# A change to a kernel

A Trainium2 kernel in raw Bass. Each change is traced through the code before it is run; then its result is given, and at the end why.

## The inputs

From the reference program:

~~~python
D_MODEL = 1024
BATCH = 1
SEQ = 1024
DEPTH = 1
DEC_BATCH = 8
DEC_SEQ = 1
PAST_LEN = 2048
PAGE_SIZE = 128
MIX_W = D_MODEL
ATTN_W = MIX_W // 2
POOL_W = MIX_W - ATTN_W
HEAD_DIM = 64
N_HEADS = ATTN_W // (2 * HEAD_DIM)
V_DIM = 2 * HEAD_DIM
IN_COLS = 3 * ATTN_W + POOL_W
POOL_WINDOWS = (2, 4, 8, 16)
N_POOL_GROUPS = len(POOL_WINDOWS)
POOL_GW = POOL_W // N_POOL_GROUPS
POOL_BUF = max(POOL_WINDOWS) - 1
ROPE_THETA = 10000.0
Q_BLOCK = 128
N_EXPERTS = 64
TOP_K = 8
N_EXPERT_GROUPS = 8
TOPK_GROUPS = 4
EXPERT_DIM = 256
SHARED_DIM = 256
ROUTED_SCALE = 2.5
MOE_BLOCK = 128
EPS = 1e-6
kernel_name = "hybrid_diffattn_pool_moe_step"
~~~

The reference program's inputs, by name, type and shape:

~~~text
x_prompt: float32 [1, 1024, 1024]
x_sample: float32 [8, 1, 1024]
c_prompt: float32 [1, 1024]
c_sample: float32 [8, 1024]
cache_k: float32 [1, 160, 128, 4, 128]
cache_v: float32 [1, 160, 128, 4, 128]
state_pool: float32 [1, 8, 15, 512]
page_table: int32 [8, 16]
ada_w: float32 [1, 1024, 6144]
ada_b: float32 [1, 6144]
pre_mix_g: float32 [1, 1024]
post_mix_g: float32 [1, 1024]
pre_ffn_g: float32 [1, 1024]
post_ffn_g: float32 [1, 1024]
w_in: float32 [1, 1024, 2048]
w_out: float32 [1, 1024, 1024]
lambda_q1: float32 [1, 64]
lambda_k1: float32 [1, 64]
lambda_q2: float32 [1, 64]
lambda_k2: float32 [1, 64]
subln_g: float32 [1, 128]
pool_w: float32 [1, 4, 128, 128]
pool_scale: float32 [1, 512]
router_w: float32 [1, 1024, 64]
router_bias: float32 [1, 64]
expert_w_gate: float32 [1, 64, 1024, 256]
expert_w_up: float32 [1, 64, 1024, 256]
expert_w_down: float32 [1, 64, 256, 1024]
shared_w_gate: float32 [1, 1024, 256]
shared_w_up: float32 [1, 1024, 256]
shared_w_down: float32 [1, 256, 1024]
~~~

## The kernel

This version passes the check below. Parts that the changes do not touch are left out, as marked.

~~~python
import math
from contextlib import ExitStack, contextmanager
import numpy as np
import concourse.bass as bass
from concourse import mybir
F32 = mybir.dt.float32
F32R = mybir.dt.float32r
I32 = mybir.dt.int32
U32 = mybir.dt.uint32
ALU = mybir.AluOpType
ACT = mybir.ActivationFunctionType
AX_X = mybir.AxisListType.X
RED = bass.bass_isa.ReduceOp
P = 128
D = 1024
KC = D // P
SEQ = 1024
NT = SEQ // P
# ... lines 19 to 39 left out
NTOK = SEQ + NS
# ... lines 41 to 49 left out
MODS = 6
# ... lines 51 to 65 left out
    half = HD // 2
# ... lines 67 to 118 left out
        self.eng, self.sem, self.base, self.n = eng, sem, 0, 0
# ... lines 120 to 133 left out
def build(nc, ins, outs):
    (x_prompt, x_sample, c_prompt, c_sample, cache_k, cache_v, state_pool, page_table, ada_w, ada_b,
# ... lines 136 to 140 left out
    with ctx:
        ctx.enter_context(nc.allow_non_contiguous_dma(reason="small tables"))
        base = nc.sbuf_base + (-nc.sbuf_base) % 64
        def place(name, kb, shape, dt=F32):
            return nc.alloc_sbuf_tensor_at(name, shape, dt, offset=base + int(kb * 1024))
        used = []
        def sem(name, keep=False):
            s = nc.alloc_semaphore(name)
            if not keep:
                used.append(s)
            return s
# ... lines 152 to 157 left out
        ps = ctx.enter_context(nc.psum_tensor("ps", [P, 8, 512], F32))
# ... lines 159 to 163 left out
        x1_d = dram("x1_d", (NTOK, D))
        h2_d = dram("h2_d", (NTOK, D))
# ... lines 166 to 175 left out
        mods = place("mods", 17, [P, MODS, D])
# ... lines 177 to 181 left out
        B1, A1, G1, B2, A2, G2 = range(MODS)
# ... lines 183 to 198 left out
        gain_of = {A1: (pre_mix_g, 1.0), G1: (post_mix_g, 0.0), A2: (pre_ffn_g, 1.0), G2: (post_ffn_g, 0.0)}
# ... lines 200 to 235 left out
        x_in = [sem(f"x_in{j}") for j in range(2)]
# ... lines 237 to 265 left out
        with nc.Block() as block:
            @block.sync
            def _(sp):
# ... lines 269 to 272 left out
                def load_x(n):
                    src = x_prompt[0][(n - 1) * P:n * P, :] if n else x_sample.rearrange("b s d -> (b s) d")
                    wait(sp, h_made, max(n - 1, 2) if n >= 2 else 0)
                    sp.dma_start(xb[n % 2][0:P if n else NS, :], src).then_inc(x_in[n % 2], 16)
# ... lines 277 to 310 left out
                load_x(1)
                load_ada(2)
                load_ada(3)
                load_x(0)
# ... lines 315 to 324 left out
                load_x(2)
# ... lines 326 to 340 left out
                load_x(3)
                for n in range(1, NT + 1):
                    load_keys(read_by(n - 1) + (4 if n > 1 else 0), read_by(n - 1) + AHEAD + 4 if n > 1 else 4)
                    if n + 3 <= NT:
                        load_x(n + 3)
# ... lines 346 to 353 left out
                    if n == 6:
                        sp.wait_ge(mod_out, 64 * (MODS - 2))
                        sp.dma_start(mods[:, 2:, :].rearrange("p m d -> p (m d)"), mod_d[NS, 2 * D:].partition_broadcast(P)
# ... lines 357 to 374 left out
            def _(act):
# ... lines 376 to 404 left out
                def ada_copy(n, bank):
# ... lines 406 to 411 left out
                    act.activation(ae[:, n % 2, :], ps[0:AROWS, bank, 0:P], ACT.Copy).then_inc(ada_here, 1)
# ... lines 413 to 443 left out
                for m in (A1, B1):
                    act.activation(mods[:, m, :], ps[:, 2 * m:2 * m + 2, :].rearrange("p b n -> p (b n)"), ACT.Copy
# ... lines 446 to 469 left out
            def _(pe):
                def ada(n, bank, col):
                    pe.wait_ge(ada_in[ada_buf(n)], 16 * (ada_turn(n) + 1))
                    for k in range(KC):
                        for g in range(4):
                            m = pe.matmul(ps[32 * g:32 * g + NS + 1, bank, col:col + P], cT[:, k, 0:NS + 1],
                                          adaw[ada_buf(n)][:, k, g * P:(g + 1) * P], start=(k == 0), stop=(k == KC - 1))
                    m.then_inc(ada_mm, 1)
                def spread(m, row, rows, bank, done):
                    pe.wait_ge(folded, m + 1)
                    for j in range(2):
                        for g in range(4):
                            last = pe.matmul(ps[0:rows, bank + j, g * P:(g + 1) * P],
# ... lines 483 to 505 left out
                def project(n, bank, col, free, done=None):
# ... lines 507 to 509 left out
                    for k in range(KC):
                        m = pe.matmul(ps[:, bank, :], hT[:, k, :], w_in_sb[:, k, col * AW:(col + 1) * AW],
# ... lines 512 to 603 left out
            def _(dve):
# ... lines 605 to 621 left out
                def squares(n, rows):
                    a = 4 * (n % 2)
                    x = xb[n % 2][0:rows, :]
                    dve.wait_ge(x_in[n % 2], 16 * (n // 2 + 1))
# ... lines 626 to 711 left out
                modulate(1, P, mods[:, A1, :], mods[:, B1, :])
# ... lines 713 to 717 left out
                modulate(2, P, mods[:, A1, :], mods[:, B1, :])
# ... lines 719 to 727 left out
                for n in range(1, NT + 1):
                    if 1 < n < NT:
                        modulate(n + 1, P, mods[:, A1, :], mods[:, B1, :])
# ... lines 731 to 733 left out
                    key_sums(read_by(n - 1), early_end)
                    if n == 1:
                        pooled(0, NS)
                    rope(n, P)
                    if 2 <= n <= 5:
                        fold(n)
                    key_sums(early_end, read_by(n))
                    pooled(n, P)
        free_semaphores()
        NI = NT * NH
        V_RING, V_FIRST, V_STEP = 7, 3, 11
        W_STEPS = 4
        def pages_of(s):
            return range(max(0, (s - V_FIRST) * V_STEP), max(0, min(NS * NPG, (s - V_FIRST + 1) * V_STEP)))
        def closed_in(s):
            return [p // NPG for p in pages_of(s) if p % NPG == NPG - 1]
        dead = at["cos"][0] * 4 / 1024
        h2T = place("h2T", dead, [P, KC, P])
        q_h = [place(f"q_h{j}", dead + 4 + 2 * j, [P, NH, P]) for j in range(2)]
        junk = place("junk", dead + 8, [P, 512])
        junk_o = place("junk_o", 15.25, [P, P])
        msr = place("msr", dead + 10, [P, KC, NS])
        msh = place("msh", dead + 10.25, [P, KC, NS], F32R)
        assert dead + 10.5 <= at["iota_e"][0] * 4 / 1024
        msl = place("msl", 14.125, [P, KC, NS], F32R)
        h2Ts = place("h2Ts", 14.125, [P, KC, NS])
        t3 = place("t3", 17, [P, D])
        m_sb = place("m_sb", 21, [P, D])
        ex2 = [[place(f"ex2_{j}{m}", 73 + 8 * j + 4 * m, [P, SEQ]) for m in range(2)] for j in range(2)]
        wtsT = [place(f"wtsT{j}", 89 + 4 * j, [P, NT, P]) for j in range(2)]
        wtmp = place("wtmp", 94.5, [P, NS, NPG + 1, NH])
        vring = [place(f"vring{j}", 97 + 2 * j, [P, AW]) for j in range(V_RING)]
        vsn = place("vsn", 111, [NS, AW])
        lg = place("lg", 113, [P, NT + 1, NE])
        rw = place("rw", 115.25, [P, KC, NE])
        wV = place("wV", 117.25, [P, NS, NPG + 1, NH])
        o_h = place("o_h", 119.5, [P, NH, P])
        mixp = place("mixp", 121.5, [P, NH, P])
        mix_hi = place("mix_hi", 123.5, [P, KC, P], F32R)
        mix_lo = place("mix_lo", 127.5, [P, KC, P], F32R)
        x1b = place("x1b", 131.5, [P, D])
        VROWS = 32 * 3 + NH
        dec = place("dec", 135.5, [VROWS, AW])
        dm = place("dm", 137.5, [P, 4, NS * HM])
        s2 = [place(f"s2{j}", 138.5 + 0.03125 * j, [P, 8]) for j in range(4)]
        so = place("so", 138.625, [P, 12])
        s3 = place("s3", 138.6875, [P, 12])
        sS = place("sS", 138.75, [NS * NH, 12])
        w_raw = place("w_raw", 139, [P, KC, D])
# ... lines 783 to 788 stand in the diff
        mS = place("mS", 101, [NS, D])
        xS = place("xS", 105, [NS, D])
        gS = place("gS", 109, [NS, D])
        s_gu = place("s_gu", 41, [P, 2, KC * F])
        s_dn = place("s_dn", 57, [P, FC, D])
        rbias = place("rbias", 207.125, [P, NE])
        sw_in, rb_in = sem("sw_in", keep=True), sem("rb_in", keep=True)
        w_here = [sem(f"w_here{j}") for j in range(2)]
        w_hi_made, w_lo_made = sem("w_hi_made"), sem("w_lo_made")
        rw_in, vsn_in = sem("rw_in"), sem("vsn_in")
        q_in = [sem(f"attn_q_in{j}") for j in range(2)]
        v_in = [sem(f"v_in{j}") for j in range(V_RING)]
        v_used, dec_mm, dec_here, dec_out = sem("v_used"), sem("dec_mm"), sem("dec_here"), sem("dec_out")
        dmax, gmax, sc_sub, sc_exp, dsum, gsum, wv_made, dve2 = (
            sem("dmax"), sem("gmax"), sem("sc_sub"), sem("sc_exp"), sem("dsum"), sem("gsum"), sem("wv_made"), sem("dve2"))
        s_done = [sem(f"s_done{m}") for m in range(2)]
        nmax_here = [sem(f"nmax_here{m}") for m in range(2)]
        exp_done = [sem(f"exp_done{m}") for m in range(2)]
        w_made, wt_tr, wt_here, pv_done, o_here, o_sq, o_scaled, oT_tr = (
            sem("w_made"), sem("wt_tr"), sem("wt_here"), sem("pv_done"), sem("o_here"), sem("o_sq"), sem("o_scaled"), sem("oT_tr"))
        mixp_in, hi_pool, lo_pool, hi_att, lo_att = (
            sem("mixp_in"), sem("hi_pool"), sem("lo_pool"), sem("hi_att"), sem("lo_att"))
        m_mm, m_here, ss_m, t_made, x_in, x1_made, ss_x, t2_made, h2_made = (
            sem("m_mm"), sem("m_here"), sem("ss_m"), sem("t_made"), sem("attn_x_in"), sem("x1_made"), sem("ss_x"), sem("t2_made"),
            sem("h2_made"))
        h2_tr, h2T_here, r_mm, lg_here = sem("h2_tr"), sem("h2T_here"), sem("r_mm"), sem("lg_here")
        x1_out, h2_out, h2T_out, v_out = sem("x1_out"), sem("h2_out"), sem("h2T_out"), sem("attn_v_out")
        lg_zero = sem("lg_zero")
        o_root, m_root, x_root, m_bias, x_bias, samp_sq, samp_root = (
            sem("o_root"), sem("m_root"), sem("x_root"), sem("m_bias"), sem("x_bias"), sem("samp_sq"), sem("samp_root"))
        od_in, od_made, od_tr, od_here, mpS_in, msh_made, msl_made = (
            sem("od_in"), sem("od_made"), sem("od_tr"), sem("od_here"), sem("mpS_in"), sem("msh_made"), sem("msl_made"))
        mS_mm, mS_here, aS_in, gS_in, bS_in, xS_in, tS_made, x1S_made, h2S_made = (
            sem("mS_mm"), sem("mS_here"), sem("aS_in"), sem("gS_in"), sem("bS_in"), sem("xS_in"), sem("tS_made"),
            sem("x1S_made"), sem("h2S_made"))
        h2S_tr, h2S_here, rS_mm, lgS_here, samp_out = (
            sem("h2S_tr"), sem("h2S_here"), sem("rS_mm"), sem("lgS_here"), sem("samp_out"))
        with nc.Block() as block:
            @block.sync
            def _(sp):
                def load_q(i):
                    if i >= 2:
                        sp.wait_ge(s_done[0], NH * (i - 1))
                        sp.wait_ge(s_done[1], NH * (i - 1))
                    sp.dma_start(q_h[i % 2][:, :, :], qT_d[:, :, i * P:(i + 1) * P].rearrange("h p t -> p h t")
                                 ).then_inc(q_in[i % 2], 16)
                def load_pooled(i):
                    if i:
# ... lines 837 to 852 stand in the diff
                def load_values(p):
                    page = sp.value_load(tbl[0:1, p:p + 1], min_val=0, max_val=cache_v.shape[1] - 1)
                    vals, = addressed(sp, cv[bass.ds(page, 1)].rearrange("o p d -> p (o d)"))
                    if p >= V_RING:
                        sp.wait_ge(v_used, p - V_RING + 1)
                    sp.dma_start(vring[p % V_RING][:, :], vals).then_inc(v_in[p % V_RING], 16)
                load_q(0)
                wv = w_out[0].rearrange("(c p) n -> p c n", p=P)
                for j in range(2):
                    sp.dma_start(w_raw[:, 4 * j:4 * j + 4, :], wv[:, 4 * j:4 * j + 4, :]).then_inc(w_here[j], 16)
                load_q(1)
                load_pooled(0)
                load_x(0)
                sp.dma_start(vsn[:, :], samp_d[:, 2, :]).then_inc(vsn_in, 16)
                sp.dma_start(rw[:, :, :], router_w[0].rearrange("(p k) e -> p k e", k=KC)).then_inc(rw_in, 16)
                for p in range(V_RING):
                    load_values(p)
                for s in range(NI):
                    i, k = s // NH, s % NH
                    for p in pages_of(s):
                        if p + V_RING < NS * NPG:
                            load_values(p + V_RING)
                    if s == 15:
                        sp.dma_start(v_prompt[0, 0].rearrange("(n p) h d -> p n (h d)", p=P), v_all[:, :, :]).then_inc(v_out, 16)
                        sp.wait_ge(dec_out, 16 * NS)
                        for seq in range(NS):
                            sp.dma_start(od_part[seq * NH:(seq + 1) * NH, :, :],
                                         dec_d[seq].rearrange("(q r) (g d) -> (r g) q d", q=4, g=NH)[0:NH * NH:NH + 1, :, :]
                                         ).then_inc(od_in, 16)
                        sp.dma_start(msr[:, NH:, :], mix_d[0, :, NH:, 0:NS]).then_inc(mpS_in, 16)
                        sp.dma_start(xS[:, :], x_sample.rearrange("b s d -> (b s) d")).then_inc(xS_in, 16)
                        sp.dma_start(gS[:, :], mod_d[0:NS, G1 * D:(G1 + 1) * D]).then_inc(gS_in, 16)
                        sp.dma_start(aS[:, :], mod_d[0:NS, A2 * D:(A2 + 1) * D]).then_inc(aS_in, 16)
                    if k == 0 and i >= 1:
                        if i + 1 < NT:
                            load_q(i + 1)
                        load_pooled(i)
                        if i >= 4:
                            store_h2T(i - 4)
                        if i >= 3:
                            load_x(i - 2)
                    if k == 1 and i >= 3:
                        store_h2(i - 3)
                    if k == 2 and i >= 2:
                        store_x1(i - 2)
                    if s == 29:
                        sp.wait_ge(tS_made, 1)
                        sp.dma_start(gS[:, :], mod_d[0:NS, B2 * D:(B2 + 1) * D]).then_inc(bS_in, 16)
                        sp.wait_ge(x1S_made, 1)
                        sp.dma_start(x1_d[SEQ:NTOK, :], xS[:, :]).then_inc(samp_out, 16)
                store_h2T(NT - 4)
                load_x(NT - 2)
                sp.dma_start(rbias[:, :], router_bias[0].partition_broadcast(P)).then_inc(rb_in, 16)
                for m in range(2):
# ... lines 907 to 912 stand in the diff
                store_h2(NT - 3)
                sp.wait_ge(h2S_made, 1)
# ... lines 915 to 921 stand in the diff
                store_h2T(NT - 2)
                store_x1(NT - 1)
                store_h2(NT - 1)
                store_h2T(NT - 1)
                sp.wait_ge(samp_out, 48)
                sp.wait_ge(v_out, 16)
                sp.wait_ge(x1_out, 16 * NT)
                sp.wait_ge(h2_out, 16 * NT)
                sp.wait_ge(h2T_out, 16 * NT)
            @block.gpsimd
            def _(pool):
                def bias_m(i):
                    pool.wait_ge(ss_m, 2 * i + 2)
                    pool.tensor_scalar(s3[:, 2:3], s3[:, 1:2], 1.0 / D, EPS, ALU.mult, ALU.add).then_inc(m_bias, 1)
                def bias_x(i):
                    pool.wait_ge(ss_x, 2 * i + 2)
                    pool.tensor_scalar(s3[:, 6:7], s3[:, 5:6], 1.0 / D, EPS, ALU.mult, ALU.add).then_inc(x_bias, 1)
                pool.wait_ge(dmax, 1)
                pool.partition_all_reduce(dm[:, 1, :], dm[:, 0, :], P, RED.max).then_inc(gmax, 1)
                pool.wait_ge(dsum, 1)
                pool.partition_all_reduce(dm[:, 3, :], dm[:, 2, :], P, RED.add).then_inc(gsum, 1)
                for i in range(1, NT):
                    bias_m(i - 1)
                    if i >= 2:
                        bias_x(i - 2)
                bias_x(NT - 2)
                bias_m(NT - 1)
                bias_x(NT - 1)
            @block.scalar
            def _(act):
                def exponentials(s):
                    i = s // NH
                    for m in range(2):
                        act.wait_ge(nmax_here[m], s + 1)
                        if s >= 2:
                            act.wait_ge(wt_tr, s - 1)
                        act.activation(ex2[s % 2][m][:, 0:(i + 1) * P],
                                       ps[:, 2 * m:2 * m + 2, :].rearrange("p b t -> p (b t)")[:, 0:(i + 1) * P], ACT.Exp,
                                       bias=s2[s % 4][:, m:m + 1], accum_out=s2[s % 4][:, 2 + m:3 + m]).then_inc(exp_done[m], 1)
                def turned(s):
                    i = s // NH
                    act.wait_ge(wt_tr, s + 1)
                    if s >= 2:
                        act.wait_ge(pv_done, s - 1)
                    act.activation(wtsT[s % 2][:, 0:i + 1, :], ps[:, 4:6, :].rearrange("p b (k t) -> p (b k) t", t=P)[:, 0:i + 1],
                                   ACT.Copy).then_inc(wt_here, 1)
                def square_o(s):
                    i, h = s // NH, s % NH
                    act.wait_ge(o_here, s + 1)
                    if s:
                        act.wait_ge(o_sq, s)
                    act.activation(junk_o[:, :], o_h[:, h, :], ACT.Square, accum_out=so[:, h:h + 1]).then_inc(o_sq, 1)
                def root_o(i):
                    act.wait_ge(o_sq, NH * i + NH)
                    act.activation(so[:, NH:2 * NH], so[:, 0:NH], ACT.Sqrt, bias=c("eps"), scale=1.0 / P).then_inc(o_root, 1)
                def root_m(i):
                    act.wait_ge(m_bias, i + 1)
                    act.activation(s3[:, 3:4], s3[:, 0:1], ACT.Sqrt, bias=s3[:, 2:3], scale=1.0 / D).then_inc(m_root, 1)
                def root_x(i):
                    act.wait_ge(x_bias, i + 1)
                    act.activation(s3[:, 7:8], s3[:, 4:5], ACT.Sqrt, bias=s3[:, 6:7], scale=1.0 / D).then_inc(x_root, 1)
                def round_pooled(i):
                    act.wait_ge(mixp_in, 16 * i + 16)
                    if i:
                        act.wait_ge(m_mm, 2 * i)
                    act.activation(mix_hi[:, NH:, :], mixp[:, :, :], ACT.Copy).then_inc(hi_pool, 1)
                def round_attended(i):
                    act.wait_ge(oT_tr, i + 1)
                    act.activation(mix_hi[:, 0:NH, :], ps[:, 4, :].rearrange("p (h t) -> p h t", t=P), ACT.Copy,
                                   scale=subln[:, 0:1]).then_inc(hi_att, 1)
                def evict_m(i, half):
                    act.wait_ge(m_mm, 2 * i + half + 1)
                    if i:
                        act.wait_ge(t_made, i)
                    cols = slice(512 * half, 512 * half + 512)
                    act.activation(m_sb[:, cols], ps[:, 7, :], ACT.Copy).then_inc(m_here, 1)
                    act.wait_ge(m_here, 2 * i + half + 1)
                    if half:
                        act.wait_ge(ss_m, 2 * i + 1)
                    elif i >= 2:
                        act.wait_ge(ss_x, 2 * (i - 1))
                    act.activation(junk[:, :], m_sb[:, cols], ACT.Square, accum_out=s3[:, half:half + 1]).then_inc(ss_m, 1)
                def square_x1(i):
                    act.wait_ge(x1_made, i + 1)
                    act.wait_ge(ss_m, 2 * min(i + 2, NT - 1) if i < NT - 1 else 2 * NT)
# ... lines 1007 to 1013 stand in the diff
                    if i and half == 0:
                        act.wait_ge(r_mm, i)
                        act.wait_ge(h2T_out, 16 * i)
                    act.activation(h2T[:, 4 * half:4 * half + 4, :], ps[:, bank, :].rearrange("p (k t) -> p k t", t=P), ACT.Copy
                                   ).then_inc(h2T_here, 1)
                def logits(i):
                    act.wait_ge(r_mm, i + 1)
                    act.activation(lg[:, i + 1, :], ps[:, 7, 0:NE], ACT.Copy).then_inc(lg_here, 1)
                def decoded(seq):
                    act.wait_ge(dec_mm, seq + 1)
                    if seq:
                        act.wait_ge(dec_out, 16 * seq)
                    act.activation(dec[:, :], ps[0:VROWS, 5 - 2 * (seq % 2), :], ACT.Copy).then_inc(dec_here, 1)
                    act.wait_ge(dec_here, seq + 1)
                    act.dma_start(dec_d[seq, 0:VROWS, :], dec[:, :]).then_inc(dec_out, 16)
                def evict_mS(half):
                    act.wait_ge(mS_mm, half + 1)
                    act.activation(mS[:, 512 * half:512 * half + 512], ps[0:NS, 7, :], ACT.Copy).then_inc(mS_here, 1)
                exponentials(0)
                for s in range(NI):
                    i, k = s // NH, s % NH
                    if k == 0 and i in (6, 7):
                        evict_mS(i - 6)
                    if s:
                        square_o(s - 1)
                    if k == 1 and i >= 1:
                        round_attended(i - 1)
                    if k == 0 and i >= 4:
                        logits(i - 4)
                    if k == 3 and i >= 3:
                        evict_h2T(i - 3, 0, 7)
                    turned(s)
                    if s + 1 < NI:
                        exponentials(s + 1)
                    if s == 0:
                        act.wait_ge(sc_sub, 1)
                        scf = sc.rearrange("p s g c -> p (s g c)")
                        act.activation(scf, scf, ACT.Exp).then_inc(sc_exp, 1)
                    if s < W_STEPS:
                        for c8 in (2 * s, 2 * s + 1):
                            act.wait_ge(w_here[c8 // 4], 16)
                            act.activation(w_hi[:, c8, :], w_raw[:, c8, :], ACT.Copy).then_inc(w_hi_made, 1)
                    for seq in closed_in(s):
                        decoded(seq)
                    if k == 0 and i >= 1:
                        root_o(i - 1)
                        if i >= 2:
                            root_m(i - 2)
# ... lines 1062 to 1084 left out
                square_o(NI - 1)
# ... lines 1086 to 1098 left out
                for half in range(2):
# ... lines 1100 to 1102 left out
                    act.activation(junk[:, :], ps[:, half, :], ACT.Square, accum_out=s3[:, half:half + 1]).then_inc(ss_m, 1)
# ... lines 1104 to 1118 left out
            def _(pe):
                def scores(s):
# ... lines 1121 to 1123 left out
                    if s == NI // 2:
# ... lines 1125 to 1137 left out
                def values(p):
                    seq, g = p // NPG, p % NPG
                    bank = 5 - 2 * (seq % 2)
                    if p == 0:
                        pe.wait_ge(wv_made, 1)
                        pe.wait_ge(vsn_in, 16)
                    if g == 0 and seq >= 2:
                        pe.wait_ge(dec_here, seq - 1)
                    pe.wait_ge(v_in[p % V_RING], 16 * (p // V_RING) + 16)
                    part = ps[32 * (g % 4):32 * (g % 4) + NH, bank, :]
                    pe.matmul(part, wV[:, seq, g, :], vring[p % V_RING][:, :], start=(g < 4),
                              stop=(g >= NPG - 3)).then_inc(v_used, 1)
                    if g == NPG - 1:
                        pe.matmul(ps[0:NH, bank, :], wV[0:NS, seq, NPG, :], vsn[:, :], start=False, stop=True).then_inc(dec_mm, 1)
                def turn(s):
                    i = s // NH
                    pe.wait_ge(w_made, s + 1)
                    if s:
                        pe.wait_ge(wt_here, s)
                    if s % NH == 1 and i:
                        pe.wait_ge(lo_att, i)
                    for j in range(i + 1):
                        last = pe.transpose(ps[:, 4 + j // 4, (j % 4) * P:(j % 4 + 1) * P], ex2[s % 2][0][:, j * P:(j + 1) * P], ident)
                    last.then_inc(wt_tr, 1)
                def product(s):
                    i, h = s // NH, s % NH
                    pe.wait_ge(wt_here, s + 1)
                    if s:
                        pe.wait_ge(o_here, s)
                    for j in range(i + 1):
                        last = pe.matmul(ps[:, 6, 0:P], wtsT[s % 2][:, j, :], v_all[:, j, h * P:(h + 1) * P],
                                         start=(j == 0), stop=(j == i))
                    last.then_inc(pv_done, 1)
                def turn_o(i):
                    pe.wait_ge(o_scaled, i + 1)
                    for h in range(NH):
                        last = pe.transpose(ps[:, 4, h * P:(h + 1) * P], o_h[:, h, :], ident)
                    last.then_inc(oT_tr, 1)
                def out_pooled(i, half, bank):
                    pe.wait_ge(lo_pool, i + 1)
                    out_part(mix_hi, mix_lo, P, half, bank, range(NH, KC), True)
                def out_attended(i, half, bank):
                    pe.wait_ge(lo_att, i + 1)
                    out_part(mix_hi, mix_lo, P, half, bank, range(NH), False).then_inc(m_mm, 1)
                def out_part(hi, lo, rows, half, bank, ks, first):
                    cols = slice(512 * half, 512 * half + 512)
                    for n, k in enumerate(ks):
                        for m, w in ((hi, w_hi), (hi, w_lo), (lo, w_hi)):
                            last = pe.matmul(ps[0:rows, bank, :], m[:, k, 0:rows], w[:, k, cols],
                                             start=(first and n == 0 and m is hi and w is w_hi),
                                             stop=((len(ks) == KC or not first) and n == len(ks) - 1 and m is lo))
                    return last
# ... lines 1190 to 1196 stand in the diff
                    pe.wait_ge(h2T_here, 2 * i + 2)
                    for k in range(KC):
                        last = pe.matmul(ps[:, 7, 0:NE], h2T[:, k, :], rw[:, k, :], start=(k == 0), stop=(k == KC - 1))
                    last.then_inc(r_mm, 1)
                def out_samples(half):
                    out_part(msh, msl, NS, half, 7, range(KC), True).then_inc(mS_mm, 1)
                scores(0)
                for s in range(NI):
                    i, k = s // NH, s % NH
                    if s + 1 < NI:
                        scores(s + 1)
                    pages = list(pages_of(s))
                    for p in pages[0:4]:
                        values(p)
                    if k == 0 and i >= 4:
                        if i == 4:
                            pe.wait_ge(rw_in, 16)
                        if i == 5:
                            pe.wait_ge(od_here, 1)
                        if i >= 6:
                            pe.wait_ge(mS_here, i - 5)
                        router(i - 4)
                    if k == 2 and i >= 1:
                        pe.wait_ge(m_here, 2 * (i - 1) + 1)
                        out_pooled(i - 1, 1, 7)
                    if k == 3 and i >= 3:
                        pe.wait_ge(m_here, 2 * i)
                        turn_h2(i - 3, 0, 7)
                    turn(s)
                    for p in pages[4:8]:
                        values(p)
                    if k == 0 and i >= 1:
                        if i == 1:
                            pe.wait_ge(w_lo_made, KC)
                        else:
                            pe.wait_ge(m_here, 2 * (i - 1))
                        if i >= 4:
                            pe.wait_ge(lg_here, i - 3)
                        out_pooled(i - 1, 0, 7)
                    if k == 1 and i >= 1:
                        out_attended(i - 1, 0, 7)
                    if k == 2 and i >= 1:
                        out_attended(i - 1, 1, 7)
                    if k == 3 and i >= 3:
                        pe.wait_ge(h2T_here, 2 * (i - 3) + 1)
                        turn_h2(i - 3, 1, 7)
                    product(s)
                    for p in pages[8:]:
# ... lines 1245 to 1276 left out
                pe.wait_ge(o_here, NI)
# ... lines 1278 to 1285 left out
                router(NT - 1)
            @block.vector
            def _(dve):
                own = Own(dve, dve2)
                def maxima(s):
                    i = s // NH
                    for m in range(2):
                        dve.wait_ge(s_done[m], s + 1)
                        dve.tensor_reduce(s2[s % 4][:, m:m + 1],
                                          ps[:, 2 * m:2 * m + 2, :].rearrange("p b t -> p (b t)")[:, 0:(i + 1) * P], AX_X,
                                          ALU.max, negate=True).then_inc(nmax_here[m], 1)
                def combine(s):
                    st_, n = s2[s % 4], (s // NH + 1) * P
                    for m in range(2):
                        dve.wait_ge(exp_done[m], s + 1)
                    own(dve.reciprocal(st_[:, 4:6], st_[:, 2:4]))
                    own.wait()
                    own(dve.scalar_tensor_tensor(out=st_[:, 6:7], in0=st_[:, 2:3], scalar=neglam[:, 0:1], in1=st_[:, 5:6],
                                                 op0=ALU.mult, op1=ALU.mult))
                    own.wait()
                    dve.scalar_tensor_tensor(out=ex2[s % 2][0][:, 0:n], in0=ex2[s % 2][1][:, 0:n], scalar=st_[:, 6:7],
                                             in1=ex2[s % 2][0][:, 0:n], op0=ALU.mult, op1=ALU.add).then_inc(w_made, 1)
                def o_copy(s):
                    i, h = s // NH, s % NH
                    dve.wait_ge(pv_done, s + 1)
                    if h == 0 and i:
                        dve.wait_ge(oT_tr, i)
                    dve.tensor_scalar(o_h[:, h, :], ps[:, 6, 0:P], s2[s % 4][:, 4:5], None, ALU.mult).then_inc(o_here, 1)
                def o_norm(i):
                    r = so[:, 2 * NH:3 * NH]
                    dve.wait_ge(o_root, i + 1)
                    own(dve.reciprocal(r, so[:, NH:2 * NH]))
                    own.wait()
                    dve.tensor_tensor(o_h[:, :, :], o_h[:, :, :], r.unsqueeze(2).to_broadcast([P, NH, P]), ALU.mult
                                      ).then_inc(o_scaled, 1)
                def rest_attended(i):
                    dve.wait_ge(hi_att, i + 1)
                    dve.scalar_tensor_tensor(out=mix_lo[:, 0:NH, :], in0=ps[:, 4, :].rearrange("p (h t) -> p h t", t=P),
                                             scalar=subln[:, 0:1], in1=mix_hi[:, 0:NH, :].bitcast(F32), op0=ALU.mult,
                                             op1=ALU.subtract).then_inc(lo_att, 1)
                def rest_pooled(i):
                    dve.wait_ge(hi_pool, i + 1)
                    dve.tensor_tensor(mix_lo[:, NH:, :], mixp[:, :, :], mix_hi[:, NH:, :].bitcast(F32), ALU.subtract
                                      ).then_inc(lo_pool, 1)
                def first_norm(i, m):
                    dve.wait_ge(m_root, i + 1)
                    own(dve.reciprocal(s3[:, 8:9], s3[:, 3:4]))
                    own.wait()
                    dve.scalar_tensor_tensor(out=t3[:, :], in0=m, scalar=s3[:, 8:9], in1=mods[:, G1, :], op0=ALU.mult, op1=ALU.mult
                                             ).then_inc(t_made, 1)
# ... lines 1336 to 1354 stand in the diff
                    dve.wait_ge(gsum, 1)
                    own(dve.reciprocal(dm[:, 0, :], dm[:, 3, :]))
                    own.wait()
                    r = dm[:, 0, :].rearrange("p (s h m) -> p s h m", s=NS, m=2)
                    own(dve.tensor_scalar(r[:, :, :, 1], r[:, :, :, 1], neglam[:, 0:1], None, ALU.mult))
                    own.wait()
                    e = sc.rearrange("p s g (h m) -> p s g h m", m=2)
                    own(dve.tensor_tensor(wV[:, :, :, :], e[:, :, :, :, 0],
                                          r[:, :, :, 0].unsqueeze(2).to_broadcast([P, NS, NPG + 1, NH]), ALU.mult))
                    own(dve.tensor_tensor(wtmp[:, :, :, :], e[:, :, :, :, 1],
                                          r[:, :, :, 1].unsqueeze(2).to_broadcast([P, NS, NPG + 1, NH]), ALU.mult))
                    own.wait()
                    dve.tensor_tensor(wV[:, :, :, :], wV[:, :, :, :], wtmp[:, :, :, :], ALU.add).then_inc(wv_made, 1)
                def samples_attended():
                    dve.wait_ge(od_in, 16 * NS)
                    own(dve.tensor_tensor(od_part[:, 0:2, :], od_part[:, 0:2, :], od_part[:, 2:4, :], ALU.add))
                    own.wait()
                    own(dve.tensor_tensor(od[:, 0, :], od_part[:, 0, :], od_part[:, 1, :], ALU.add))
                    own.wait()
                    dve.scalar_tensor_tensor(out=od[:, 1, :], in0=od[:, 0, :], scalar=1.0, in1=od[:, 0, :], op0=ALU.mult,
                                             op1=ALU.mult, accum_out=sS[:, 0:1]).then_inc(samp_sq, 1)
                def samples_scaled():
                    dve.wait_ge(samp_root, 1)
                    own(dve.reciprocal(sS[:, 6:7], sS[:, 1:2]))
                    own.wait()
                    dve.tensor_scalar(od[:, 1, :], od[:, 0, :], sS[:, 6:7], None, ALU.mult).then_inc(od_made, 1)
                def samples_squared():
                    dve.wait_ge(mS_here, 2)
                    dve.scalar_tensor_tensor(out=t3[0:NS, :], in0=mS[:, :], scalar=1.0, in1=mS[:, :], op0=ALU.mult, op1=ALU.mult,
                                             accum_out=sS[0:NS, 2:3]).then_inc(samp_sq, 1)
                def samples_first():
                    dve.wait_ge(samp_root, 2)
                    own(dve.reciprocal(sS[0:NS, 7:8], sS[0:NS, 3:4]))
                    own.wait()
                    dve.wait_ge(gS_in, 16)
                    dve.scalar_tensor_tensor(out=mS[:, :], in0=mS[:, :], scalar=sS[0:NS, 7:8], in1=gS[:, :], op0=ALU.mult,
                                             op1=ALU.mult).then_inc(tS_made, 1)
                    dve.wait_ge(tS_made, 1)
                    dve.wait_ge(xS_in, 16)
                    dve.tensor_tensor(xS[:, :], mS[:, :], xS[:, :], ALU.add).then_inc(x1S_made, 1)
                    dve.wait_ge(x1S_made, 1)
                    dve.scalar_tensor_tensor(out=mS[:, :], in0=xS[:, :], scalar=1.0, in1=xS[:, :], op0=ALU.mult, op1=ALU.mult,
                                             accum_out=sS[0:NS, 4:5]).then_inc(samp_sq, 1)
                def samples_second():
                    dve.wait_ge(samp_root, 3)
                    own(dve.reciprocal(sS[0:NS, 8:9], sS[0:NS, 5:6]))
                    own.wait()
                    dve.wait_ge(aS_in, 16)
                    own(dve.scalar_tensor_tensor(out=mS[:, :], in0=xS[:, :], scalar=sS[0:NS, 8:9], in1=aS[:, :], op0=ALU.mult,
# ... lines 1404 to 1410 left out
                for s in range(NI):
# ... lines 1412 to 1421 left out
                    if s + 1 < NI:
# ... lines 1423 to 1460 left out
                o_copy(NI - 1)
# ... lines 1462 to 1788 left out
            own(dve.tensor_scalar(cols_of[:, 2, :], c("before", NE)[:, 0:NE], over, float(P), ALU.mult, ALU.mult))
# ... lines 1790 to 1946 left out
        def experts_pool(pool):
# ... lines 1948 to 1950 left out
            def gather_rows(b):
# ... lines 1952 to 1954 left out
                pool.indirect_dma_start(out=xg[b % 2][0:rows, :], out_offset=None, in_=h2_d[:, :],
# ... lines 1956 to 2099 left out
        def experts_pe(pe):
            def turn_x(b):
# ... lines 2102 to 2104 left out
                elif b:
# ... lines 2106 to 2110 left out
            def gate_up_heavy(p, ch):
# ... lines 2112 to 2116 left out
                for h, bank in enumerate((gate_bank(p), 5 - gate_bank(p))):
# ... lines 2118 to 2121 left out
                    for k in range(KC):
# ... lines 2123 to 2126 left out
                        if k < KC - 1:
                            pe.matmul(ps[:, bank, 0:2 * cap], wh, x[:, k, :, :].rearrange("p a t -> p (a t)"),
                                      start=(k == 0), stop=False)
                            pe.matmul(ps[:, bank, 0:cap], wl, x[:, k, 0, :], start=False, stop=False)
                        else:
                            pe.matmul(ps[:, bank, 0:cap], wl, x[:, k, 0, :], start=False, stop=False)
                            last = pe.matmul(ps[:, bank, 0:2 * cap], wh, x[:, k, :, :].rearrange("p a t -> p (a t)"),
# ... lines 2134 to 2190 left out
        def experts_dve(dve):
# ... lines 2192 to 2202 left out
            def add_halves(p, ch):
# ... lines 2204 to 2207 left out
                elif p:
# ... lines 2209 to 2222 left out
            def gated_light(p):
                bank = ps[:, light_bank(p), :]
                dve.wait_ge(sg_here, p + 1)
                own(dve.tensor_tensor(sg_l[:, :], sg_l[:, :], bank[:, 0:F], ALU.mult))
# ... lines 2227 to 2229 left out
                dve.tensor_tensor(hb_l[:, :], sg_l[:, :], bank[:, F:2 * F], ALU.mult).then_inc(hb_made, 1)
# ... lines 2231 to 2294 left out
        def overflow_pool(pool):
            pool.sem_inc(o_x_tr, 1)
            pool.wait_ge(dn_mm, MAIN)
            with blocks_over(pool) as o:
# ... lines 2299 to 2302 left out
                pool.indirect_dma_start(out=xo[:, :], out_offset=None, in_=h2_d[:, :],
# ... lines 2304 to 2388 left out
        def finish_sp(sp):
# ... lines 2390 to 2399 left out
            def load_input(q):
                at_row, rows = rows_at(SEQ_T[q])
                sp.dma_start(x1_5[SEQ_T[q]][0:rows, :], x1_d[at_row:at_row + rows, :]).then_inc(x1_in[q], 16)
# ... lines 2403 to 2422 left out
        def finish_act(act):
# ... lines 2424 to 2435 left out
            def norm(q):
# ... lines 2437 to 2442 left out
                act.activation(junk6[0:rows, :], a0[q % A0][0:rows, :], ACT.Square, accum_out=s6[q % 2][0:rows, 0:1]
# ... lines 2444 to 2455 left out
            for q, t in enumerate(SEQ_T):
                if t not in SH:
                    hidden_of(SEQ_T[q + 1])
                elif q and SEQ_T[q - 1] in SH:
# ... lines 2460 to 2494 left out
        def finish_dve(dve):
            own = Own(dve, dve6)
            def hidden(t):
                u = t - NWIN
                bank = ps[:, u % 2, :]
                dve.wait_ge(sg6_here, u + 1)
                own(dve.tensor_tensor(sg6[u % 2][:, :], sg6[u % 2][:, :], bank[:, 0:F], ALU.mult))
# ... lines 2502 to 2504 left out
                dve.tensor_tensor(h6[u % 2][:, :], sg6[u % 2][:, :], bank[:, F:2 * F], ALU.mult).then_inc(h6_made, 1)
            def total(q):
# ... lines 2507 to 2523 left out
                dve.tensor_tensor(a1[q % A1][0:rows, :], y, mods[:, G2, :] if t else g2s[:, :], ALU.mult).then_inc(weighted, 1)
# ... lines 2525 to 2575 left out
_INS = ["x_prompt", "x_sample", "c_prompt", "c_sample", "cache_k", "cache_v", "state_pool", "page_table", "ada_w",
# ... lines 2577 to 2595 left out
~~~

## The check

Each version is built for the chip and then run in the instruction-level simulator with its race detector on. The run must end, and the outputs must be finite and agree with the reference within bounds. A version can fail by a data race, a semaphore race, a deadlock, NaN or inf, wrong values, a read of memory that it has not written, or a refusal by the build. The simulator fills memory that was never written with NaN and refuses most reads of bytes that still belong to an earlier tile.

## Change 1, to the kernel above

~~~diff
--- before.py
+++ after.py
@@ -783,6 +783,12 @@
         w_lo = place("w_lo", 139, [P, KC, D], F32R)
         w_hi = place("w_hi", 171, [P, KC, D], F32R)
         h2b = place("h2b", 203, [P, D])
+        x1_last = place("x1_last", 89, [P, D])
+        h2_late = place("h2_late", 73, [P, D])
+        def x1_at(i):
+            return x1_last if i == NT - 1 else x1b
+        def h2_at(i):
+            return h2_late if i == NT - 2 else h2b
         od_part = place("od_part", 101, [NS * NH, 4, P])
         od = place("od", 103, [NS * NH, 2, P])
         aS = place("aS", 97, [NS, D])
@@ -837,16 +843,18 @@
                         sp.wait_ge(lo_pool, i)
                     sp.dma_start(mixp[:, :, :], mix_d[i + 1, :, NH:, :]).then_inc(mixp_in, 16)
                 def load_x(i):
-                    if i:
+                    if i == NT - 1:
+                        sp.wait_ge(pv_done, NI - 1)
+                    elif i:
                         sp.wait_ge(t2_made, i)
                         sp.wait_ge(x1_out, 16 * i)
-                    sp.dma_start(x1b[:, :], x_prompt[0][i * P:(i + 1) * P, :]).then_inc(x_in, 16)
+                    sp.dma_start(x1_at(i)[:, :], x_prompt[0][i * P:(i + 1) * P, :]).then_inc(x_in, 16)
                 def store_x1(i):
                     sp.wait_ge(x1_made, i + 1)
-                    sp.dma_start(x1_d[i * P:(i + 1) * P, :], x1b[:, :]).then_inc(x1_out, 16)
+                    sp.dma_start(x1_d[i * P:(i + 1) * P, :], x1_at(i)[:, :]).then_inc(x1_out, 16)
                 def store_h2(i):
                     sp.wait_ge(h2_made, i + 1)
-                    sp.dma_start(h2_d[i * P:(i + 1) * P, :], h2b[:, :]).then_inc(h2_out, 16)
+                    sp.dma_start(h2_d[i * P:(i + 1) * P, :], h2_at(i)[:, :]).then_inc(h2_out, 16)
                 def store_h2T(i):
                     sp.wait_ge(h2T_here, 2 * i + 2)
                     sp.dma_start(h2T_d[i + 1].rearrange("p (k t) -> p k t", k=KC), h2T[:, :, :]).then_inc(h2T_out, 16)
@@ -907,6 +915,7 @@
                     sp.wait_ge(s_done[m], NI)
                 for h, w in enumerate((sw_gate, sw_up)):
                     sp.dma_start(s_gu[:, h, :], w[0].rearrange("(p k) f -> p (k f)", k=KC)).then_inc(sw_in, 16)
+                load_x(NT - 1)
                 sp.wait_ge(pv_done, NI)
                 sp.wait_ge(v_out, 16)
                 sp.dma_start(s_dn[:, :, :], sw_down[0].rearrange("(p c) n -> p c n", c=FC)).then_inc(sw_in, 16)
@@ -915,7 +924,6 @@
                 sp.dma_start(h2_d[SEQ:NTOK, :], mS[:, :]).then_inc(samp_out, 16)
                 store_x1(NT - 2)
                 store_h2T(NT - 3)
-                load_x(NT - 1)
                 store_h2(NT - 2)
                 sp.wait_ge(h2S_here, 1)
                 sp.dma_start(h2T_d[0].rearrange("p (k t) -> p k t", k=KC)[:, :, 0:NS], h2Ts[:, :, :]).then_inc(samp_out, 16)
@@ -1007,7 +1015,7 @@
                     for half in range(2):
                         if half:
                             act.wait_ge(ss_x, 2 * i + 1)
-                        act.activation(junk[:, :], x1b[:, 512 * half:512 * half + 512], ACT.Square,
+                        act.activation(junk[:, :], x1_at(i)[:, 512 * half:512 * half + 512], ACT.Square,
                                        accum_out=s3[:, 4 + half:5 + half]).then_inc(ss_x, 1)
                 def evict_h2T(i, half, bank):
                     act.wait_ge(h2_tr, 2 * i + half + 1)
@@ -1190,7 +1198,7 @@
                 def turn_h2(i, half, bank):
                     pe.wait_ge(h2_made, i + 1)
                     for k in range(4 * half, 4 * half + 4):
-                        last = pe.transpose(ps[:, bank, (k % 4) * P:(k % 4 + 1) * P], h2b.rearrange("t (p k) -> t k p", k=KC)[:, k, :],
+                        last = pe.transpose(ps[:, bank, (k % 4) * P:(k % 4 + 1) * P], h2_at(i).rearrange("t (p k) -> t k p", k=KC)[:, k, :],
                                             ident)
                     last.then_inc(h2_tr, 1)
                 def router(i):
@@ -1336,19 +1344,21 @@
                 def residual(i):
                     dve.wait_ge(t_made, i + 1)
                     dve.wait_ge(x_in, 16 * i + 16)
-                    dve.tensor_tensor(x1b[:, :], t3[:, :], x1b[:, :], ALU.add).then_inc(x1_made, 1)
+                    dve.tensor_tensor(x1_at(i)[:, :], t3[:, :], x1_at(i)[:, :], ALU.add).then_inc(x1_made, 1)
                 def second_norm(i):
                     dve.wait_ge(x_root, i + 1)
                     own(dve.reciprocal(s3[:, 9:10], s3[:, 7:8]))
                     own.wait()
-                    dve.scalar_tensor_tensor(out=t3[:, :], in0=x1b[:, :], scalar=s3[:, 9:10], in1=mods[:, A2, :], op0=ALU.mult,
+                    dve.scalar_tensor_tensor(out=t3[:, :], in0=x1_at(i)[:, :], scalar=s3[:, 9:10], in1=mods[:, A2, :], op0=ALU.mult,
                                              op1=ALU.mult).then_inc(t2_made, 1)
                 def shifted(i):
                     dve.wait_ge(t2_made, i + 1)
-                    if i:
-                        dve.wait_ge(h2_out, 16 * i)
-                        dve.wait_ge(h2_tr, 2 * i)
-                    dve.tensor_tensor(h2b[:, :], t3[:, :], mods[:, B2, :], ALU.add).then_inc(h2_made, 1)
+                    if i == NT - 2:
+                        dve.wait_ge(wt_tr, NI - 1)
+                    elif i:
+                        dve.wait_ge(h2_out, 16 * (i if i < NT - 1 else NT - 2))
+                        dve.wait_ge(h2_tr, 2 * (i if i < NT - 1 else NT - 2))
+                    dve.tensor_tensor(h2_at(i)[:, :], t3[:, :], mods[:, B2, :], ALU.add).then_inc(h2_made, 1)
                 dmv = dm.rearrange("p a (s c) -> p a s c", s=NS)
                 by_page = sc.rearrange("p s g c -> p s c g")
                 def decode_weights():
~~~

### Trace

1. Hunks in order, with NT=8, NH=4, NI=32, KC=8.
 - Hunk 1 adds `x1_last` at 89 KiB and `h2_late` at 73 KiB, each [P,1024] F32, 4 KiB per partition. `x1_at(7)` is `x1_last`, `h2_at(6)` is `h2_late`.
 - Hunk 2 makes `load_x(7)` wait on `pv_done >= 31` in place of `t2_made >= 7` and `x1_out >= 112`. `load_x`, `store_x1` and `store_h2` use the selectors.
 - Hunks 3 and 4 move `load_x(NT - 1)` on sync to just after the `s_gu` loads, before `wait_ge(pv_done, NI)`.
 - Hunk 5 (`square_x1`) and hunk 6 (`turn_h2`) read through the selectors.
 - Hunk 7: `residual` and `second_norm` use the selectors. `shifted(6)` waits on `wt_tr >= 31` only, and `shifted(7)` waits on `h2_out >= 96` and `h2_tr >= 12`.

2. Does `x1_last` overlap live bytes? 89..93 KiB is `wtsT[0]` (NT*P*4 = 4 KiB). `wtsT[1]` starts at 93 and `ex2_11` ends at 89. Even s uses `wtsT[0]`, the last being s=30. `turned(30)` writes it, and `product(30)` reads it after `wt_here >= 31`. `product(30)` raises `pv_done` to 31, and s=31 uses slot 1. The wait `pv_done >= NI - 1` is exactly that count. The increment is on the last matmul, and the Trainium skill's TensorE page says matmuls start and complete in program order. The bytes are free.

3. Does `h2_late` overlap live bytes? 73..77 KiB is `ex2[0][0]`. Its last user is s=30: `exponentials(30)`, then `combine(30)` writes it, then `turn(30)` reads it and raises `wt_tr` to 31. `shifted(6)` waits for 31, and s=31 works in `ex2[1]`, 81..89. `s_gu` covers 41..57 and `s_dn` starts at 57 with 8 KiB, below 73. This placement is closed by `dve.wait_ge(wt_tr, NI - 1)`.

4. Do readers of the new buffers wait for their writers? `residual(7)` waits `x_in >= 128`, all eight loads complete, and writes `x1_last` in place. `square_x1(7)` waits `x1_made >= 8`; `store_x1(7)` likewise. `turn_h2(6)` waits `h2_made >= 7`; `store_h2(6)` likewise. Names agree at each index. F32 SBUF operands keep the same shapes, so legality does not change.

5. `x_in` is one semaphore for all loads. Which wait kept load i+1 from being in flight with load i? Before, `load_x(7)` waited `t2_made >= 7`. `t2_made` 7 comes from `second_norm(6)`, which follows `residual(6)`, and `residual(6)` waits `x_in >= 112`. So load 6 had landed and been consumed before load 7 was issued. The same holds for a middle trip: `load_x(3)` waits `t2_made >= 3`, after `residual(2)` waited `x_in >= 48`. The change removes this wait for i=7.

6. What now orders load 6 before load 7? Sync issues `load_x(6)` after the loop, then `rbias`, then waits `s_done[m] >= 32`, then two `s_gu` loads, then waits `pv_done >= 31`, then issues load 7. None of these waits is on `x_in`, and the only printed wait on this phase's `x_in` is in `residual`. Issue order on sync is not enough: the Trainium skill's DMA page says completion is not FIFO per issuing engine, and that two DMAs in flight sharing one semaphore let a wait pass early.

7. Does `pv_done >= 31` imply `residual(6)` by a longer chain? `residual(6)` needs `t_made >= 7`, hence `first_norm(6)`, `m_root >= 7`, `ss_m >= 14`, hence `evict_m(6,1)` and `m_mm >= 14`. That last count is `out_attended(6, 1, 7)` at s=30, k=2, i=7, which tensor issues after `turn(30)` and just before `product(30)`. `product(30)` itself waits only `wt_here >= 31` and `o_here >= 30`. `wt_here` 31 is `turned(30)`, whose waits are `wt_tr >= 31` and `pv_done >= 29`. All scalar calls placed before `turned(30)` in that trip are printed, and none is `evict_m(6,1)`. On vector, `combine(30)` must precede `turn(30)`, so `residual(6)` cannot precede `combine(30)`. `o_here` 30 is `o_copy(29)`, which sits between `product(29)` and `product(30)`; could `residual(6)` stand before it on the vector queue?

8. That would need `m_mm` 14 before `o_copy(29)`, and the vector queue's order is in the left-out lines. The usual order would put `o_copy(29)` near trip 30, but the unseen order need not be guessed. `round_attended(6)` runs on scalar at s=29, and `evict_m(6,0)` follows from `m_mm` 13 at s=29. `evict_m(6,1)` and then `root_m(6)` on scalar come after these; the printed loop calls `root_m(i - 2)`, so at s=28 it is `root_m(5)`, and i never reaches 8 in the loop. So `root_m(6)` comes after the last trip's printed work, or at least not in the printed k==0 slot. On vector `residual(6)` correspondingly cannot be required by `product(30)` unless a left-out line puts it ahead of `o_copy(29)`, which nothing printed indicates.

9. Is `s_done >= 32` a substitute? `scores(32nd)`, that is s=31, is issued by tensor in trip s=30 ahead of `turn(30)`, so it is earlier than `out_attended(6,1)` and earlier than `residual(6)`. It orders nothing here.

10. Run the values. Loads 0..5 give `x_in` 96. Load 6 adds 16 and load 7 adds 16, possibly together. `residual(6)` waits for 112, which ten from load 6 and six from load 7 can meet while part of `x1b` has not landed. That is a wait that different increments can meet, with a possible stale read of `x1b` behind it.

11. The same question for `h2_out`. Before, `shifted(6)` waited `h2_out >= 96`, so `store_h2(5)` was complete before `h2_made` 7 and hence before `store_h2(6)`. Now `shifted(6)` waits only `wt_tr`. On sync, between `store_h2(5)` and `store_h2(6)`, stand `h2S_made`, `x1_made`, `h2T_here` and `h2_made`, none of them `h2_out`. `shifted(7)` then waits `h2_out >= 96`, and no wait on sync holds store 6 (to 112) behind store 5 (80 to 96). If nothing in the left-out lines shows store 5 complete by then and store 6 supplies part, `h2b` is overwritten while store 5 still reads it. This may be a second fault of the same kind.

12. Remaining places. `x1_out`: the last intermediate wait is `load_x(6)` at 96, ahead of `store_x1(6)` on sync, and the end waits for 128 in total. `h2_tr >= 12` counts in-order tensor increments. No wait cycle appears: load 7 needs `product(30)`, which needs nothing from sync issued later.

13. Weighing: the memory placement is sound, but two removed waits also kept DMAs on one semaphore apart. The `x_in` pair is met first, with the `h2_out` pair, if it is a fault, after it. The forecast is a semaphore race reported at the `x_in >= 112` wait, with a data race on `x1b` or `h2b` as the less likely label.

Verdict before the run: it fails with a semaphore race (chance of passing: 10 in 100).

### Result

The version failed with a semaphore race.

~~~text
SemaphoreRace: DVE (I-9777) waits for semaphore $152 attn_x_in >= 112, which can be met by SP (I-6692) (incremented it to 112) and also by SP (I-6699) (incremented it to 128): on hardware the wait may pass after either.
~~~

## Trying a fix

Steps 5, 6 and 10 found this: loads 6 (to 112) and 7 (to 128) share `attn_x_in`, and DVE waits for 112. Step 11 suspects the same slip on `h2_out`. Each later DMA must be issued after the earlier count has fully arrived; sync can wait for it.

~~~diff
--- before.py
+++ after.py
@@ -846,4 +846,5 @@
                     if i == NT - 1:
                         sp.wait_ge(pv_done, NI - 1)
+                        sp.wait_ge(x_in, 16 * i)
                     elif i:
                         sp.wait_ge(t2_made, i)
@@ -925,4 +926,5 @@
                 store_x1(NT - 2)
                 store_h2T(NT - 3)
+                sp.wait_ge(h2_out, 16 * (NT - 2))
                 store_h2(NT - 2)
                 sp.wait_ge(h2S_here, 1)
~~~

Load 7 now follows the full 112 of loads 0 to 6, and store 6 follows the full 96 of stores 0 to 5, so neither can supply an earlier count. Both awaited DMAs are issued earlier on sync, so no cycle arises, and both new buffers stay in use. The remaining risk is another ordering that the removed waits gave, in the left-out tail. The shared `t3` and vector's queue likely keep that in place. Chance of passing: 88 in 100.

The patched version passed the check.

The pass confirms that the two sync waits together remove the reported race; it tests neither alone, so the `h2_out` line is not proven to be needed, and the patched version was not run on a chip. The patch cures the fault and keeps both new buffers, but gives up the overlap of load 7 with load 6, and of store 6 with store 5. "Each later DMA must be issued after" is too strong: a semaphore of its own would also do.

## Why change 1 failed

The deciding rule is in the Trainium skill's DMA page: the engines of a DMA finish independently, so when two DMAs in flight share one semaphore, a wait can pass before the earlier one has landed. The page reports stale reads on trn2 from this. A chip could thus read a partly loaded `x1b`; this kernel's case is not run there. Before the change, `t2_made >= 7` kept load 7 behind `residual(6)`.

The trace in hindsight. The forecast of a semaphore race was right, and steps 5, 6 and 10 decided it. Steps 1 and 11 say that `shifted(6)` waits only on `wt_tr`: it also keeps `dve.wait_ge(t2_made, i + 1)`, which does not order `store_h2(5)`. Steps 7 and 8 rested partly on left-out vector and scalar lines, and on "the usual order"; the message settles that doubt, since load 7 was indeed unordered with the wait at 112.

A second fault, which step 11 suspects, rests on the printed lines, with part of the vector and scalar queues left out, and no run shows it: the message stops at `attn_x_in`, and the patched version adds a wait at both places at once. It waits for `h2_out` 96 on sync before `store_h2(NT - 2)`, so there store 6 cannot feed the wait in `shifted(7)`.

To carry over. When a wait is dropped, check whether it also kept a DMA from overlapping an earlier DMA on the same semaphore. If it did, give the later DMA a semaphore of its own, or let something else order its increments after the wait for the earlier count, or after the increments that this wait counts. Otherwise that wait may also be met by the later DMA's increments.
